# A change to a kernel

A Trainium2 kernel in raw Bass. Each change is traced through the code before it is run; then its result is given, and at the end why.

## The inputs

From the reference program:

~~~python
D_MODEL = 1024
BATCH = 1
SEQ = 256
DEPTH = 2
DEC_BATCH = 8
DEC_SEQ = 1
PAST_LEN = 1024
PAGE_SIZE = 128
CONV_W = D_MODEL // 4
CONV_K = 31
POOL_W = D_MODEL // 4
POOL_WINDOWS = (2, 4, 8, 16)
POOL_GROUPS = len(POOL_WINDOWS)
POOL_GW = POOL_W // POOL_GROUPS
POOL_BUF = max(POOL_WINDOWS) - 1
HEAD_DIM = 64
ATTN_W = D_MODEL - CONV_W - POOL_W
N_HEADS = ATTN_W // HEAD_DIM
N_KV_HEADS = 2
IDX_HEADS = 4
IDX_DIM = 64
INDEX_TOPK = 256
ROPE_THETA = 500000.0
ROPE_FRAC = 4
Q_BLOCK = 128
D_FF = 2816
D_MIX = CONV_W + POOL_W + ATTN_W
NORM_EPS = 1e-6
IN_SPLITS = (2 * CONV_W, POOL_W, ATTN_W, N_KV_HEADS * HEAD_DIM, N_KV_HEADS * HEAD_DIM,
             IDX_HEADS * IDX_DIM, IDX_DIM, IDX_HEADS)
D_IN = sum(IN_SPLITS)
kernel_name = 'hymba_conv_pool_dsa_decoder_step'
~~~

The reference program's inputs, by name, type and shape:

~~~text
x_prompt: float32 [1, 256, 1024]
x_sample: float32 [8, 1, 1024]
cache_k: float32 [2, 80, 128, 2, 64]
cache_v: float32 [2, 80, 128, 2, 64]
cache_kidx: float32 [2, 80, 128, 64]
state_conv: float32 [2, 8, 30, 256]
state_pool: float32 [2, 8, 15, 256]
page_table: int32 [8, 8]
ffn1_norm_pre: float32 [2, 1024]
ffn1_w_gate: float32 [2, 1024, 2816]
ffn1_w_up: float32 [2, 1024, 2816]
ffn1_w_down: float32 [2, 2816, 1024]
ffn1_norm_post: float32 [2, 1024]
mix_norm_pre: float32 [2, 1024]
w_in: float32 [2, 1024, 1860]
conv_dw: float32 [2, 31, 256]
conv_dw_bias: float32 [2, 256]
conv_ln_gain: float32 [2, 256]
conv_ln_bias: float32 [2, 256]
conv_pw: float32 [2, 256, 256]
pool_w: float32 [2, 4, 64, 64]
pool_scale: float32 [2, 256]
w_out: float32 [2, 1024, 1024]
mix_norm_post: float32 [2, 1024]
ffn2_norm_pre: float32 [2, 1024]
ffn2_w_gate: float32 [2, 1024, 2816]
ffn2_w_up: float32 [2, 1024, 2816]
ffn2_w_down: float32 [2, 2816, 1024]
ffn2_norm_post: float32 [2, 1024]
~~~

## The kernel

This version passes the check below. Parts that the changes do not touch are left out, as marked.

~~~python
from contextlib import ExitStack
import numpy as np
import concourse.bass as bass
from concourse import mybir
F32, F32R, I32 = mybir.dt.float32, mybir.dt.float32r, mybir.dt.int32
AL = mybir.AluOpType
ACT = mybir.ActivationFunctionType
AX = mybir.AxisListType
D, DFF, DEPTH = 1024, 2816, 2
NP, NB = 256, 8
NT = NP + NB
KD, KF = D // 128, DFF // 128
HD, NH, IH = 64, 8, 4
PAGE, NPG = 128, 8
PAST = PAGE * NPG
TOPK_P, TOPK_S = 64, 256
CK, PB = 31, 15
EPS = 1e-6
SCALE = HD ** -0.5
# ... lines 20 to 24 left out
RAW, SPLIT, KV = 6, 3, 4
TAIL = 3
PRE1, POST1, PREM, POSTM, PRE2, POST2, PRE1N = (8 * i for i in range(7))
DW = 56
DWB, LNG, LNB, PSC = DW + 2 * CK, DW + 2 * CK + 2, DW + 2 * CK + 4, DW + 2 * CK + 6
NPAR = PSC + 2
C_ID, C_PERM, C_DUP, C_DUPP, C_SWAP, C_ONE = (128 * i for i in range(6))
C_COS = 768
C_SIN = C_COS + NT
C_CNT = C_SIN + NT
C_CA0 = C_CNT + 2 * NT
C_CA1 = C_CA0 + 128
# ... lines 37 to 39 left out
NCONST = C_OWN + 128
# ... lines 41 to 44 left out
BIG = 1e30
TAKEN = -2e38
SIGNALS = dict(
# ... lines 48 to 50 left out
    x_hi=24, x_lo=24, sq_pre=24, mm_pre=24, rms_pre=3, rstd=3,
    chunk=15, perm=8, rope=8, wi_t=1, wi_mask=1, wi_x=1, wi_w=1, swap=1, lq=1,
    idx_p=4, idx_relu=4, v_t=1, v_nat=1, count=8, digit=8, conv_s=1, idx_d=1, idx_dr=1, idx_s=1, idx_x=1, pool_c=1,
    mask_p=1, mask_s=1, la=1,
# ... lines 55 to 61 stand in the diff
)
FIRST = dict(y_new=8, w_hi=3, w_lo=3, x_hi=8, x_lo=8, sq_pre=8, mm_pre=8, rms_pre=1, rstd=1,
             unit_done=1, gs=1, us=1, mid=1, h_lo=1)
def build(nc, xT, wts, par, cst, ptab, digits, kT, vC, kxT, scT, spT,
          yT, okT, ovT, okiT, ocP, ocS, opP, opS):
    ctx = ExitStack()
    with ctx:
        at = [nc.sbuf_base + 64 - nc.sbuf_base % 64]
        def place(name, shape, dt, where=at):
            n = 4 * int(np.prod(shape[1:]))
            t = nc.alloc_sbuf_tensor_at(name, shape, dt, offset=where[0])
            where[0] += -(-n // 32) * 32
            assert where[0] <= nc.sbuf_usable_end, (name, where[0])
            return t
# ... lines 76 to 83 left out
        vx = place("vx", [128, NB - KV, PAST], F32, vx_at)
# ... lines 85 to 87 left out
        h_hi = place("h_hi", [128, KF, NT], F32R)
        s1_end = at[0]
        s2 = [at[0] + 4 * KD * NT]
        h_lo = place("h_lo", [128, KF, NT], F32R)
# ... lines 92 to 99 left out
        rstd = place("rstd", [128, NT], F32)
        junk = place("junk", [128, 8], F32)
        pars = place("pars", [128, NPAR], F32)
        con = place("con", [128, NCONST], F32)
        tab = place("tab", [1, NB * NPG], I32)
        epsb = place("epsb", [128, 2], F32)
# ... lines 106 to 110 left out
        cpart = place("cpart", [128, 4, 2 * NP], F32, s_dg)
# ... lines 112 to 117 left out
        osb = place("osb", [128, 2, 128], F32)
# ... lines 119 to 126 left out
        ak = place("ak", [128, NT], F32, s1)
        av = place("av", [128, NT], F32, s1)
        X = place("X", [128, NS], F32, s1)
        crs = place("crs", [128, NT], F32, s1)
# ... lines 131 to 134 left out
        wk1 = place("wk1", [128, 256], F32, s2)
        wk0 = place("wk0", [128, 128], F32, s2)
# ... lines 137 to 142 left out
        wi = place("wi", [128, 2, IH], F32)
# ... lines 144 to 149 stand in the diff
        radi = place("radi", [128, 3 + len(SHIFTS)], I32)
        bias = place("bias", [128, 384], F32)
        bias1, bias0 = bias[:, 0:256], bias[:, 256:384]
# ... lines 153 to 155 left out
        pT = place("pT", [128, 2, 384], F32, s_kx)
        psm = place("psm", [128, PAST + 1], F32, s_kx)
        smx = place("smx", [128, 4], F32)
        pTs = place("pTs", [128, NPG, 64], F32, s_kx)
        stack = place("stack", [128, 32], F32)
        dg = place("dg", [128, 64], F32)
        t2 = place("t2", [128, NH, NB], F32)
        ms = place("ms", [128, 4, NB], F32)
        cv = place("cv", [128, 2, NT], F32)
        cg = place("cg", [128, 2, NT], F32)
        cacc = place("cacc", [128, 2, NT], F32, s_gs)
        csq = place("csq", [128, 2, NT], F32, s_sq)
        ctmp = place("ctmp", [128, 2, NB, CK], F32)
        cp_hi = place("cp_hi", [128, 2, NT], F32R, s_gs)
        cp_lo = place("cp_lo", [128, 2, NT], F32R, s_gs)
        xp = place("xp", [128, 2, NT], F32, s_sq)
# ... lines 172 to 174 left out
        pl_hi = place("pl_hi", [128, 2, NT], F32R, s_sq)
        pl_lo = place("pl_lo", [128, 2, NT], F32R)
        assert s_kx[0] <= kx_end and s_gs[0] <= gs_end and s_sq[0] <= s_gs0
        PS = ctx.enter_context(nc.psum_tensor("PS", [128, 8, 512], F32))
        sem = {n: ctx.enter_context(nc.semaphore(n)) for n in SIGNALS}
        raw_full = [ctx.enter_context(nc.semaphore(f"raw_full{i}")) for i in range(RAW)]
# ... lines 181 to 187 stand in the diff
            for n in ("setup", "inputs", "tables", "pars_full", "kx_full", "state_full", "stored"))
        block = ctx.enter_context(nc.Block())
        ident = con[:, C_ID:C_ID + 128]
# ... lines 191 to 197 stand in the diff
        @block.sync
        def _(sp):
            def unit(n, i=0):
                if not isinstance(i, int) or n >= RAW:
                    sp.wait_ge(sem["w_hi"], i * RAW + (n - RAW + 1))
                    sp.wait_ge(sem["w_lo"], i * RAW + (n - RAW + 1))
                src = wts[n] if isinstance(i, int) else \
                    wts[bass.ds(i * RAW + n, 1)].rearrange("a p n -> p (a n)")
                sp.dma_start(raw[:, n % RAW, :], src).then_inc(raw_full[n % RAW], 16)
            def page(n):
                return sp.value_load(tab[0:1, n:n + 1] if isinstance(n, int) else tab[0:1, bass.ds(n, 1)], min_val=0, max_val=kT.shape[1] - 1)
# ... lines 209 to 232 left out
            for L in range(DEPTH):
# ... lines 234 to 259 left out
                sp.wait_ge(sem["unit_done"], at_layer(L, "unit_done", U_MIX + N_IN - 1))
                first_values(L, 0, places)
# ... lines 262 to 267 stand in the diff
                    unit(n)
                n = L * UNITS + U_FFN2
                last = (L + 1) * UNITS + (RAW if L + 1 < DEPTH else TAIL)
                with sp.Fori(0, (last - n) // RAW) as i:
# ... lines 272 to 275 left out
            for i, d in enumerate(ORDER):
                sp.wait_ge(sem["h_new"], at_layer(DEPTH - 1, "h_new", SIGNALS["h_new"] - KD + i + 1))
                sp.dma_start(yT[:, d, :], h[:, d, :]).then_inc(result, 16)
            sp.wait_ge(result, KD * 16)
        def raw_ready(e, L, u, i=0):
            e.wait_ge(raw_full[u % RAW], L * (16 * UNITS // RAW) + i * 16 + 16 * (u // RAW + 1))
        def split_free(e, L, u, i=0):
            e.wait_ge(sem["unit_done"], at_layer(L, "unit_done", i * RAW + (u - SPLIT + 1)))
        @block.scalar
        def _(act):
            def split(L, u, i=0, first=False):
                raw_ready(act, L, u, i)
                if not first:
                    split_free(act, L, u, i)
                act.activation(w_hi[:, u % SPLIT, :], raw[:, u % RAW, :], ACT.Copy).then_inc(sem["w_hi"], 1)
            def warm(i, func):
                act.activation(junk[:, i:i + 1], epsb[:, 0:1], func)
# ... lines 293 to 327 left out
                    act.activation(out, us[:, f % 3, :], ACT.Copy).then_inc(sem["h_hi"], 1)
# ... lines 329 to 344 left out
            def mixer(L):
                u0 = U_MIX
                def tanh(c):
                    act.wait_ge(sem["chunk"], at_layer(L, "chunk", 5 + 2 * c))
                    act.activation(cg[:, c, :], cg[:, c, :], ACT.Tanh, scale=0.5).then_inc(sem["tanh"], 1)
# ... lines 350 to 376 left out
                act.activation(X[:, PAST:], PS[:, 6, 0:1], ACT.Copy).then_inc(sem["idx_x"], 1)
# ... lines 378 to 381 left out
                act.activation(vn[:, :, :], PS[:, 6, 128:384].rearrange(
                    "p (a b) -> p a b", a=2), ACT.Copy).then_inc(sem["v_nat"], 1)
                for m in range(12, 18):
# ... lines 385 to 404 stand in the diff
                        for b, (lo, hi) in enumerate(((0, 256), (256, 384))):
                            t = sp_[:, j % 2, a, lo:hi]
                            ins = act.activation(t, t, ACT.Exp, scale=SCALE,
# ... lines 408 to 458 stand in the diff
            act.wait_ge(inputs, 48)
            act.wait_ge(setup, 1)
            for u in range(TAIL):
                act.wait_ge(raw_full[u], 16)
                act.activation(w_hi[:, u, :], raw[:, u, :], ACT.Copy).then_inc(sem["w_hi"], 1)
            for d in ORDER:
                act.activation(x_hi[:, d, :], h[:, d, :], ACT.Copy,
                               scale=pars[:, PRE1 + d:PRE1 + d + 1]).then_inc(sem["x_hi"], 1)
                act.activation(sq[:, d, :], h[:, d, :], ACT.Square).then_inc(sem["sq_pre"], 1)
            act.wait_ge(sem["mm_pre"], KD)
            act.activation(rstd[:, :], PS[:, 7, 0:NT], ACT.Sqrt, scale=1.0 / D,
                           bias=epsb[:, 0:1]).then_inc(sem["rms_pre"], 1)
# ... lines 471 to 478 left out
        def _(dve):
            tt, ts, stt = dve.tensor_tensor, dve.tensor_scalar, dve.scalar_tensor_tensor
            def split(L, u, i=0):
                raw_ready(dve, L, u, i)
                split_free(dve, L, u, i)
                dve.wait_ge(sem["w_hi"], L * UNITS + i * RAW + (u + 1))
                tt(w_lo[:, u % SPLIT, :], raw[:, u % RAW, :],
                    w_hi[:, u % SPLIT, :].bitcast(F32), AL.subtract).then_inc(sem["w_lo"], 1)
# ... lines 487 to 492 left out
            def step(L, ins):
                steps[0] += 1
                ins.then_inc(sem["step"], 1)
                return steps[0]
            def after(L, k):
                dve.wait_ge(sem["step"], at_layer(L, "step", k))
# ... lines 499 to 514 left out
                dve.reciprocal(rstd[:, :], rstd[:, :]).then_inc(sem["rstd"], 1)
# ... lines 516 to 523 left out
                    dve.wait_ge(sem["h_lo"], at_layer(L, "h_lo", i * 3 + (f0 + max(f - 2, 0))))
                    tt(us[:, f % 3, :], PS[:, 2 * (f % 3) + 1, 0:NT], rstd[:, :], AL.mult).then_inc(sem["us"], 1)
                def lo(f, k, i=0):
                    dve.wait_ge(sem["h_hi"], at_layer(L, "h_hi", i * 3 + (f0 + f + 1)))
# ... lines 528 to 531 left out
                    tt(out, us[:, f % 3, :], hi.bitcast(F32), AL.subtract).then_inc(sem["h_lo"], 1)
                dve.wait_ge(sem["rstd"], at_layer(L, "rstd", n))
# ... lines 534 to 550 left out
            def mixer(L):
# ... lines 552 to 557 left out
                    ins.then_inc(sem["chunk"], 1)
# ... lines 559 to 569 left out
                    dve.wait_ge(sem["tanh"], at_layer(L, "tanh", c + 1))
# ... lines 571 to 573 left out
                    stt(stc[:, c, :, CK - 1], cg[:, c, NP:], 1.0, cv[:, c, NP:], AL.add, AL.mult).then_inc(sem["glu"], 1)
# ... lines 575 to 582 left out
                def top8():
                    for work, top in ((wk1, best), (wk0, best0)):
                        dve.max(top[:, :], work[:, :])
                    dve.drain()
                    for work, top in ((wk1, best), (wk0, best0)):
                        dve.match_replace(work[:, :], top[:, :], work[:, :], TAKEN)
                    dve.drain()
# ... lines 590 to 607 left out
                def digit(i):
                    dve.wait_ge(sem["digit"], at_layer(L, "digit", i + 1))
                    unit = 2.0 ** SHIFTS[i]
                    linked(ts(found, PS[:, 6, 448 + i:449 + i], unit if SHIFTS[i] else 0.5, -unit, AL.mult, AL.add))
                    if i < len(SHIFTS) - 1:
                        tt(trial, found, radi[:, i + 1:i + 2], AL.bitwise_or)
                    linked(tt(prefix, prefix, found, AL.bitwise_or))
                    if i < len(SHIFTS) - 1:
                        linked(tt(trial, trial, prefix, AL.bitwise_or))
# ... lines 617 to 619 left out
                    .then_inc(sem["stack"], 1)
                dve.wait_ge(sem["rstd"], at_layer(L, "rstd", 1))
# ... lines 622 to 672 left out
                ins.then_inc(sem["conv_s"], 1)
# ... lines 674 to 694 left out
                digit(4)
# ... lines 696 to 704 stand in the diff
                for j in range(4):
# ... lines 706 to 714 left out
                for g in range(4):
                    rows, w = slice(64 * (g % 2), 64 * (g % 2) + 64), 2 << g
                    ins = dve.tensor_reduce(pw[rows, g // 2, NP:], stp[rows, g // 2, :, PB + 1 - w:], AX.X, AL.add)
# ... lines 718 to 731 stand in the diff
                        dve.wait_ge(sem["p_t"], at_layer(L, "p_t", 2 * j - 2))
                    s = sp_[:, j % 2, :, :]
                    linked(tt(s, PS[:, 2:4, 0:384], bias[:, :].unsqueeze(1).to_broadcast([128, 2, 384]), AL.add))
                    dve.tensor_reduce(spm[:, j % 2, 0:4:2], s[:, :, 0:256], AX.X, AL.max)
                    k = step(L, dve.tensor_reduce(spm[:, j % 2, 1:4:2], s[:, :, 256:384], AX.X, AL.max))
                    after(L, k)
                    ts(spm[:, j % 2, :], spm[:, j % 2, :], -SCALE, None, AL.mult).then_inc(sem["s_masked"], 1)
                def norm(j):
                    dve.wait_ge(sem["p_exp"], at_layer(L, "p_exp", j + 1))
                    after(L, step(L, dve.reciprocal(sps[:, j % 2, :], sps[:, j % 2, :])))
                    for b, (lo, hi) in enumerate(((0, 256), (256, 384))):
                        t = sp_[:, j % 2, :, lo:hi]
                        ins = tt(t, t, sps[:, j % 2, b:4:2].unsqueeze(2).to_broadcast([128, 2, hi - lo]), AL.mult)
                    ins.then_inc(sem["p_norm"], 1)
# ... lines 746 to 753 left out
                def chosen(ranked):
                    after(L, ranked)
                    linked(stt(ties[:, :], ties[:, :], room, equal[:, :], AL.is_le, AL.mult))
# ... lines 757 to 783 stand in the diff
                    AL.mult, AL.add)
# ... lines 785 to 824 stand in the diff
            dve.memset(LA[:, :], 0.0).then_inc(sem["unit_done"], 1)
            for t, name in ((LQ, "gs"), (gp, "us"), (pp, "mid"), (osb, "h_lo")):
# ... lines 827 to 829 left out
            dve.memset(epsb[:, 1:2], 4 * EPS).then_inc(setup, 1)
# ... lines 831 to 841 left out
            dve.reciprocal(rstd[:, :], rstd[:, :]).then_inc(sem["rstd"], 1)
# ... lines 843 to 854 left out
                dve.sem_inc(sem["step"], SIGNALS["step"] - steps[0])
        @block.tensor
        def _(pe):
            def three(out, w, cols, hi, lo, start, stop):
                pe.matmul(out, w_hi[:, w, cols], hi, start=start, stop=False)
                pe.matmul(out, w_hi[:, w, cols], lo, start=False, stop=False)
                return pe.matmul(out, w_lo[:, w, cols], hi, start=False, stop=stop)
            def split_ready(L, u, i=0):
                pe.wait_ge(sem["w_lo"], L * UNITS + i * RAW + (u + 1))
            def col(k):
                return slice(128 * k, 128 * k + 128)
# ... lines 866 to 913 left out
                    pe.wait_ge(sem["h_lo"], at_layer(L, "h_lo", i * 6 + (f0 + k + 1)))
# ... lines 915 to 934 left out
            def mixer(L):
# ... lines 936 to 939 left out
                        pe.wait_ge(sem["chunk"], at_layer(L, "chunk", m - 1))
# ... lines 941 to 943 left out
                    pe.wait_ge(sem["chunk"], at_layer(L, "chunk", m + 1))
# ... lines 945 to 950 left out
                def digit(i):
                    pe.wait_ge(sem["count"], at_layer(L, "count", i + 1))
                    pe.matmul(PS[:, 6, 448 + i:449 + i], con[:, C_OWN:C_OWN + 128], rad[:, 1:2],
                              start=True, stop=True).then_inc(sem["digit"], 1)
# ... lines 955 to 967 left out
                        ins.then_inc(sem["conv"], 1)
                def fold():
                    pe.wait_ge(sem["c_part"], at_layer(L, "c_part", 4))
                    for i in range(4):
                        ins = pe.matmul(PS[32 * i:32 * i + 32, 7, :], stack[:, :], cpart[:, i, :],
                                        start=True, stop=True)
                    ins.then_inc(sem["c_fold"], 1)
# ... lines 975 to 1023 left out
                pe.wait_ge(sem["glu"], at_layer(L, "glu", 2))
                pe.wait_ge(sem["diag"], at_layer(L, "diag", 2))
                pe.wait_ge(sem["idx_relu"], at_layer(L, "idx_relu", 4))
                pe.wait_ge(sem["chunk"], at_layer(L, "chunk", 9))
                pe.wait_ge(sem["idx_x"], at_layer(L, "idx_x", 1))
# ... lines 1029 to 1058 stand in the diff
                        pe.wait_ge(sem["la"], at_layer(L, "la", 1))
                        pe.wait_ge(sem["idx_x"], at_layer(L, "idx_x", 1))
                    for q in range(KV):
                        pe.wait_ge(kv_full[q], L * 384 + 128 * (s + 1))
                    for c in range(2):
                        for q in range(KV):
                            ins = pe.matmul(PS[32 * q:32 * q + 32, 4 + c, :], queries(s, q),
                                            kv[:, q, 512 * c:512 * c + 512], start=(s == 0), stop=(s == 1))
                            if c == 1:
                                ins.then_inc(sem["k_used"], 1)
                def scores(j):
                    if j == 0:
                        pe.wait_ge(sem["rope"], at_layer(L, "rope", 8))
                    else:
                        pe.wait_ge(sem["s_masked"], at_layer(L, "s_masked", j))
                    for a in range(2):
                        rows = slice(64 * a, 64 * a + 64)
                        pe.matmul(PS[:, 2 + a, 0:256], aq[rows, j, 128:256], ak[rows, 0:256], start=True, stop=True)
# ... lines 1077 to 1140 stand in the diff
                    source = kv if s else vx
# ... lines 1142 to 1177 stand in the diff
                half_out(0, False).then_inc(sem["unit_done"], 1)
# ... lines 1179 to 1198 left out
        def _(pool):
# ... lines 1200 to 1226 left out
            with pool.Fori(0, DEPTH) as L:
# ... lines 1228 to 1235 left out
                pool.wait_ge(sem["glu"], at_layer(L, "glu", 2))
# ... lines 1237 to 1239 left out
                pool.wait_ge(sem["stack"], at_layer(L, "stack", 1))
                pool.wait_ge(sem["idx_d"], at_layer(L, "idx_d", 1))
                for c in range(2):
                    pool.tensor_tensor(dgw[:, c, :, :],
                                       stack[:, :].unsqueeze(1).to_broadcast([128, CK, 32]),
                                       pars[:, DW + CK * c:DW + CK * c + CK].unsqueeze(2).to_broadcast([128, CK, 32]),
                                       AL.mult).then_inc(sem["diag"], 1)
                pool.wait_ge(sem["rope"], at_layer(L, "rope", 4))
                pool.wait_ge(sem["chunk"], at_layer(L, "chunk", 9))
                pool.dma_start(out(okT), ak[:, :]).then_inc(stored, 16)
# ... lines 1250 to 1261 stand in the diff
                total_of = lambda o, a, b: pool.tensor_tensor(o, a, b, AL.add)
# ... lines 1263 to 1307 left out
        rows = slice(64 * (g % 2), 64 * (g % 2) + 64)
# ... lines 1309 to 1333 left out
    mixed = np.concatenate([np.arange(512)] + [512 + o - 768 for o in order[9:13]])
# ... lines 1335 to 1352 left out
    col = lambda v: v.reshape(-1, 128).T
# ... lines 1354 to 1366 left out
        kT=a["cache_k"].reshape(DEPTH, n_phys, PAGE, 128).transpose(0, 1, 3, 2),
        vC=a["cache_v"].reshape(DEPTH, n_phys, PAGE, 128),
# ... lines 1369 to 1393 left out
~~~

## The check

Each version is built for the chip and then run in the instruction-level simulator with its race detector on. The run must end, and the outputs must be finite and agree with the reference within bounds. A version can fail by a data race, a semaphore race, a deadlock, NaN or inf, wrong values, a read of memory that it has not written, or a refusal by the build. The simulator fills memory that was never written with NaN and refuses most reads of bytes that still belong to an earlier tile.

## Change 1, to the kernel above

~~~diff
--- before.py
+++ after.py
@@ -55,7 +55,7 @@
     s_p=4, s_masked=4, p_exp=4, p_norm=4, p_t=8, p_tc=8, o_p=4, o_hi=4, o_lo=4,
     s_s=1, s_smax=1, p_sexp=1, p_snorm=1, p_st=1, p_stc=1, k_used=8, v_used=2, o_sc=1, o_st=1, o_ms=1,
     o_shi=1, o_slo=1, dg=1,
-    tanh=2, glu=2, stack=1, diag=2, conv=1, c_part=4, c_fold=1, conv_p=1, c_sum=1, c_cent=1, c_sq=1, c_var=1, c_rms=1, c_norm=1, c_silu=1,
+    tanh=2, glu=2, stack=1, diag=2, conv=1, c_part=4, c_fold=1, conv_p=1, c_sum=1, c_cent=1, c_sq=1, c_var=1, c_rms=1, c_norm=1, c_half=1, c_tanh=1, c_silu=1,
     c_hi=1, c_lo=1, c_out=1, c_ohi=1, c_olo=1,
     pool_x=1, pool_y=1, pl_hi=1, pl_lo=1, pl_ohi=1, pl_olo=1,
     step=400, pstep=60, astep=40,
@@ -144,6 +144,7 @@
         w4 = place("w4", [128, 4, 32], F32)
         wx = place("wx", [128, 128], F32)
         kn = place("kn", [128, 4], F32)
+        half_ln = place("half_ln", [128, 4], F32)
         best = place("best", [128, 8], F32)
         best0 = place("best0", [128, 8], F32)
         rad = place("rad", [128, 8], F32)
@@ -181,7 +182,6 @@
         kv_full = [ctx.enter_context(nc.semaphore(f"kv_full{i}")) for i in range(KV)]
         result = ctx.enter_context(nc.semaphore("result"))
         vx_full = ctx.enter_context(nc.semaphore("vx_full"))
-        vx_late = ctx.enter_context(nc.semaphore("vx_late"))
         layout = ctx.enter_context(nc.semaphore("layout"))
         setup, inputs, tables, pars_full, kx_full, state_full, stored = (
             ctx.enter_context(nc.semaphore(n))
@@ -191,7 +191,7 @@
         own_rows = ident.rearrange("p (q t h) -> p h q t", q=4, t=4)[:, :, :, 0:2]
         heads = lambda t: t.rearrange("p (h q s) -> p h q s", h=NH, q=4)
         ones = con[:, C_ONE:C_ONE + 128]
-        CONV_BANKS = (3, 4, 5, 7)
+        CONV_BANKS = (3, 7, 0, 1)
         def at_layer(L, name, k):
             return L * SIGNALS[name] + (k + FIRST.get(name, 0))
         ffn_loop = (KF - 1) // 3
@@ -262,6 +262,11 @@
                 for q in range(KV):
                     batch(kT, L, q, places[2 * q + 1], "k_used", q + 1)
                 first_values(L, 1, places)
+                with sp.Fori(0, NPG) as g:
+                    for q in (2, 3):
+                        sp.dma_start(vx[:, q, bass.ds(g * PAGE, PAGE)],
+                                     vC[L, bass.ds(page(g + 2 * q * NPG), 1)].rearrange("b p n -> (b p) n")) \
+                            .then_inc(vx_full, 16)
                 for q in range(KV):
                     batch(vC, L, q, places[2 * q + 1], "k_used", KV + q + 1)
                 for n in range(end, L * UNITS + U_FFN2):
@@ -385,20 +390,28 @@
                     split(L, u0 + m)
                     if 13 <= m < 17:
                         rope(aq[:, m - 13, :], 2)
-                    if m == 15:
-                        act.wait_ge(sem["conv"], at_layer(L, "conv", 1))
-                        for i, bank in enumerate(CONV_BANKS):
-                            act.activation(cpart[:, i, :], PS[:, bank, :], ACT.Copy).then_inc(sem["c_part"], 1)
                 act.wait_ge(sem["chunk"], at_layer(L, "chunk", 15))
                 for c in range(2):
                     act.activation(pp[:, c, PB:], xp[:, c, 0:NP], ACT.Copy)
                     ins = act.activation(stp[:, c, :, PB], xp[:, c, NP:], ACT.Copy)
                 ins.then_inc(sem["pool_c"], 1)
+                act.wait_ge(sem["conv"], at_layer(L, "conv", 1))
+                for i, bank in enumerate(CONV_BANKS):
+                    act.activation(cpart[:, i, :], PS[:, bank, :], ACT.Copy).then_inc(sem["c_part"], 1)
                 act.wait_ge(sem["c_fold"], at_layer(L, "c_fold", 1))
                 for c in range(2):
                     ins = act.activation(cacc[:, c, 0:NP], PS[:, 7, NP * c:NP * c + NP], ACT.Identity,
                                          bias=pars[:, DWB + c:DWB + c + 1])
                 ins.then_inc(sem["conv_p"], 1)
+                warm(0, ACT.Sqrt)
+                act.wait_ge(sem["c_cent"], at_layer(L, "c_cent", 1))
+                act.activation(csq[:, :, :], cacc[:, :, :], ACT.Square).then_inc(sem["c_sq"], 1)
+                act.wait_ge(sem["c_var"], at_layer(L, "c_var", 1))
+                act.activation(crs[:, :], PS[:, 1, 0:NT], ACT.Sqrt, scale=1.0 / 256, bias=epsb[:, 0:1]).then_inc(sem["c_rms"], 1)
+                warm(6, ACT.Exp)
+                act.wait_ge(sem["s_smax"], at_layer(L, "s_smax", 1))
+                act.activation(psm[:, :], psm[:, :], ACT.Exp, scale=SCALE,
+                               bias=smx[:, 1:2], accum_out=smx[:, 2:3]).then_inc(sem["p_sexp"], 1)
                 def exps(j):
                     act.wait_ge(sem["s_masked"], at_layer(L, "s_masked", j + 1))
                     for a in range(2):
@@ -408,51 +421,60 @@
                                                  bias=spm[:, j % 2, 2 * a + b:2 * a + b + 1],
                                                  accum_out=sps[:, j % 2, 2 * a + b:2 * a + b + 1])
                     ins.then_inc(sem["p_exp"], 1)
-                exps(0)
-                for j in range(4):
-                    if j < 3:
-                        exps(j + 1)
+                def heads_in(j):
                     for a in range(2):
                         act.wait_ge(sem["p_t"], at_layer(L, "p_t", 2 * j + a + 1))
                         if j:
                             act.wait_ge(sem["o_p"], at_layer(L, "o_p", j))
-                        act.activation(pT[:, a, :], PS[:, (7, 0)[a], 0:384], ACT.Copy).then_inc(sem["p_tc"], 1)
+                        act.activation(pT[:, a, :], PS[:, (7, 5)[a], 0:384], ACT.Copy).then_inc(sem["p_tc"], 1)
+                def heads_hi(j):
                     act.wait_ge(sem["o_p"], at_layer(L, "o_p", j + 1))
-                    act.activation(h_hi[:, 4 + j, 0:NP], PS[:, 1, 0:NP], ACT.Copy).then_inc(sem["o_hi"], 1)
-                act.wait_ge(sem["c_cent"], at_layer(L, "c_cent", 1))
-                act.activation(csq[:, :, :], cacc[:, :, :], ACT.Square).then_inc(sem["c_sq"], 1)
-                act.wait_ge(sem["s_smax"], at_layer(L, "s_smax", 1))
-                act.activation(psm[:, :], psm[:, :], ACT.Exp, scale=SCALE,
-                               bias=smx[:, 1:2], accum_out=smx[:, 2:3]).then_inc(sem["p_sexp"], 1)
-                act.wait_ge(sem["c_var"], at_layer(L, "c_var", 1))
-                act.activation(crs[:, :], PS[:, 1, 0:NT], ACT.Sqrt, scale=1.0 / 256, bias=epsb[:, 0:1]).then_inc(sem["c_rms"], 1)
+                    act.activation(h_hi[:, 4 + j, 0:NP], PS[:, 6, 0:NP], ACT.Copy).then_inc(sem["o_hi"], 1)
+                exps(0)
                 act.wait_ge(sem["p_st"], at_layer(L, "p_st", 1))
-                act.activation(pTs[:, :, :].rearrange("p c (q r) -> p c q r", q=4),
-                               PS[:, 6:8, :].rearrange("p a b -> p (a b)").rearrange(
-                                   "p (c q x) -> p c q x", c=NPG, q=4)[:, :, :, 0:16], ACT.Copy).then_inc(sem["p_stc"], 1)
+                for k, bank in enumerate((0, 4)):
+                    ins = act.activation(pTs[:, 4 * k:4 * k + 4, :].rearrange("p c (q r) -> p c q r", q=4),
+                                         PS[:, bank, :].rearrange("p (c q x) -> p c q x", c=4, q=4)[:, :, :, 0:16],
+                                         ACT.Copy)
+                ins.then_inc(sem["p_stc"], 1)
+                exps(1)
+                heads_in(0)
+                heads_hi(0)
                 act.wait_ge(sem["c_norm"], at_layer(L, "c_norm", 1))
-                for c in range(2):
-                    ins = act.activation(cacc[:, c, :], cacc[:, c, :], ACT.Silu,
-                                         scale=pars[:, LNG + c:LNG + c + 1], bias=pars[:, LNB + c:LNB + c + 1])
-                ins.then_inc(sem["c_silu"], 1)
+                act.wait_ge(sem["c_half"], at_layer(L, "c_half", 1))
+                for c in range(2):
+                    ins = act.activation(cacc[:, c, :], cacc[:, c, :], ACT.Identity,
+                                         scale=half_ln[:, c:c + 1], bias=half_ln[:, 2 + c:3 + c])
+                ins.then_inc(sem["c_tanh"], 1)
+                act.wait_ge(sem["c_tanh"], at_layer(L, "c_tanh", 1))
+                act.activation(csq[:, :, :], cacc[:, :, :], ACT.Tanh).then_inc(sem["c_tanh"], 1)
+                exps(2)
+                act.wait_ge(sem["v_used"], at_layer(L, "v_used", 2))
+                for q in range(4):
+                    ins = act.activation(osb[32 * q:32 * q + 8, :, :], PS[32 * q:32 * q + 8, 4, 0:256].rearrange(
+                        "p (a b) -> p a b", a=2), ACT.Copy)
+                ins.then_inc(sem["o_sc"], 1)
+                heads_in(1)
                 act.wait_ge(sem["c_silu"], at_layer(L, "c_silu", 1))
                 act.activation(cp_hi[:, :, :], cacc[:, :, :], ACT.Copy).then_inc(sem["c_hi"], 1)
+                heads_hi(1)
+                exps(3)
                 act.wait_ge(sem["pool_y"], at_layer(L, "pool_y", 1))
                 act.activation(pl_hi[:, :, :], pw[:, :, :], ACT.Copy).then_inc(sem["pl_hi"], 1)
+                act.wait_ge(sem["o_ms"], at_layer(L, "o_ms", 1))
+                act.activation(h_hi[:, 4:8, NP:], ms[:, :, :], ACT.Copy).then_inc(sem["o_shi"], 1)
                 act.wait_ge(sem["c_out"], at_layer(L, "c_out", 1))
-                act.activation(h_hi[:, 0:2, :], PS[:, 4:6, 0:NT], ACT.Copy).then_inc(sem["c_ohi"], 1)
+                act.activation(h_hi[:, 0:2, :], PS[:, 0:2, 0:NT], ACT.Copy).then_inc(sem["c_ohi"], 1)
+                heads_in(2)
                 act.wait_ge(sem["unit_done"], at_layer(L, "unit_done", u0 + N_IN))
                 for c in range(2):
-                    ins = act.activation(h_hi[:, 2 + c, :], PS[:, 6 + c, 0:NT], ACT.Copy,
+                    ins = act.activation(h_hi[:, 2 + c, :], PS[:, c, 0:NT], ACT.Copy,
                                          scale=pars[:, PSC + c:PSC + c + 1])
                 ins.then_inc(sem["pl_ohi"], 1)
-                act.wait_ge(sem["v_used"], at_layer(L, "v_used", 2))
-                for q in range(4):
-                    ins = act.activation(osb[32 * q:32 * q + 8, :, :], PS[32 * q:32 * q + 8, 2:4, 0:128], ACT.Copy)
-                ins.then_inc(sem["o_sc"], 1)
+                heads_hi(2)
+                heads_in(3)
+                heads_hi(3)
                 split(L, u0 + 18)
-                act.wait_ge(sem["o_ms"], at_layer(L, "o_ms", 1))
-                act.activation(h_hi[:, 4:8, NP:], ms[:, :, :], ACT.Copy).then_inc(sem["o_shi"], 1)
                 warm(0, ACT.Sqrt)
                 for m in range(19, 25):
                     split(L, u0 + m)
@@ -696,9 +718,7 @@
                 count(5)
                 for c in range(2):
                     dve.wait_ge(sem["unit_done"], at_layer(L, "unit_done", u0 + 13 + c + 1))
-                    p = PS[:, (13 + c) % 2, 0:NT]
-                    tt(xp[:, c, :], p, rstd[:, :], AL.mult).then_inc(sem["chunk"], 1)
-                    split(L, u0 + 16 + c)
+                    tt(xp[:, c, :], PS[:, (13 + c) % 2, 0:NT], rstd[:, :], AL.mult).then_inc(sem["chunk"], 1)
                 dve.wait_ge(sem["rope"], at_layer(L, "rope", 8))
                 blocks = LA[:, :].rearrange("p (s x) -> p s x", s=2)[:, :, 0:128].rearrange(
                     "p s (q h) -> p s q h", q=4)
@@ -718,14 +738,8 @@
                 ins.then_inc(sem["pool_x"], 1)
                 digit(6)
                 count(7)
-                top8()
-                top8()
-                a = step(L, ts(bias1[:, :], wk1[:, :], TAKEN / 2, -BIG, AL.is_gt, AL.mult))
-                b = step(L, ts(bias0[:, :], wk0[:, :], TAKEN / 2, -BIG, AL.is_gt, AL.mult))
-                after(L, a)
-                step(L, tt(bias1[:, :], bias1[:, :], con[:, C_CA1:C_CA1 + 256], AL.add))
-                after(L, b)
-                after(L, step(L, tt(bias0[:, :], bias0[:, :], con[:, C_CA0:C_CA0 + 128], AL.add)))
+                split(L, u0 + 16)
+                split(L, u0 + 17)
                 def masked(j):
                     dve.wait_ge(sem["s_p"], at_layer(L, "s_p", j + 1))
                     if j >= 2:
@@ -757,27 +771,24 @@
                     return step(L, stt(Z[:, :], Z[:, :], -1.0, ties[:, :], AL.add, AL.add))
                 def heads_out(j):
                     dve.wait_ge(sem["o_hi"], at_layer(L, "o_hi", j + 1))
-                    tt(h_lo[:, 4 + j, 0:NP], PS[:, 1, 0:NP],
+                    tt(h_lo[:, 4 + j, 0:NP], PS[:, 6, 0:NP],
                         h_hi[:, 4 + j, 0:NP].bitcast(F32), AL.subtract).then_inc(sem["o_lo"], 1)
-                masked(0)
+                ts(half_ln[:, :], pars[:, LNG:LNG + 4], 0.5, None, AL.mult).then_inc(sem["c_half"], 1)
                 above()
-                masked(1)
-                norm(0)
                 ranked = equals()
-                norm(1)
-                masked(2)
-                selected = chosen(ranked)
-                heads_out(0)
-                norm(2)
-                masked(3)
-                heads_out(1)
-                norm(3)
-                heads_out(2)
-                heads_out(3)
+                top8()
+                top8()
                 dve.wait_ge(sem["c_sum"], at_layer(L, "c_sum", 1))
                 for c in range(2):
                     ins = stt(cacc[:, c, :], PS[:, 1, 0:NT], -1.0 / 256, cacc[:, c, :], AL.mult, AL.add)
                 ins.then_inc(sem["c_cent"], 1)
+                selected = chosen(ranked)
+                a = step(L, ts(bias1[:, :], wk1[:, :], TAKEN / 2, -BIG, AL.is_gt, AL.mult))
+                b = step(L, ts(bias0[:, :], wk0[:, :], TAKEN / 2, -BIG, AL.is_gt, AL.mult))
+                after(L, a)
+                step(L, tt(bias1[:, :], bias1[:, :], con[:, C_CA1:C_CA1 + 256], AL.add))
+                after(L, b)
+                biased = step(L, tt(bias0[:, :], bias0[:, :], con[:, C_CA0:C_CA0 + 128], AL.add))
                 after(L, selected)
                 dve.wait_ge(sem["s_s"], at_layer(L, "s_s", 1))
                 stt(psm[:, 0:PAST], Z[:, 0:PAST], BIG, PS[:, 4:6, :].rearrange("p a b -> p (a b)"),
@@ -785,40 +796,55 @@
                 linked(stt(psm[:, PAST:], Z[:, PAST:], BIG, PS[:, 6, 0:1], AL.mult, AL.add))
                 linked(dve.reduce_max(smx[:, 0:1], psm[:, :], AX.X))
                 ts(smx[:, 1:2], smx[:, 0:1], -SCALE, None, AL.mult).then_inc(sem["s_smax"], 1)
+                after(L, biased)
+                masked(0)
                 dve.wait_ge(sem["p_sexp"], at_layer(L, "p_sexp", 1))
                 after(L, step(L, dve.reciprocal(smx[:, 3:4], smx[:, 2:3])))
                 ts(psm[:, :], psm[:, :], smx[:, 3:4], None, AL.mult).then_inc(sem["p_snorm"], 1)
                 dve.wait_ge(sem["p_snorm"], at_layer(L, "p_snorm", 1))
                 ts(heads(dg[:, :]), own_rows, psm[:, PAST:], None, AL.mult).then_inc(sem["dg"], 1)
+                masked(1)
+                norm(0)
                 dve.wait_ge(sem["c_rms"], at_layer(L, "c_rms", 1))
                 linked(dve.reciprocal(crs[:, :], crs[:, :]))
                 for c in range(2):
                     ins = tt(cacc[:, c, :], cacc[:, c, :], crs[:, :], AL.mult)
                 ins.then_inc(sem["c_norm"], 1)
+                masked(2)
+                norm(1)
+                heads_out(0)
+                dve.wait_ge(sem["c_tanh"], at_layer(L, "c_tanh", 2))
+                stt(cacc[:, :, :], csq[:, :, :], 1.0, cacc[:, :, :], AL.add, AL.mult).then_inc(sem["c_silu"], 1)
+                masked(3)
+                norm(2)
                 dve.wait_ge(sem["c_hi"], at_layer(L, "c_hi", 1))
                 tt(cp_lo[:, :, :], cacc[:, :, :], cp_hi[:, :, :].bitcast(F32), AL.subtract).then_inc(sem["c_lo"], 1)
+                heads_out(1)
                 dve.wait_ge(sem["pl_hi"], at_layer(L, "pl_hi", 1))
                 tt(pl_lo[:, :, :], pw[:, :, :], pl_hi[:, :, :].bitcast(F32), AL.subtract).then_inc(sem["pl_lo"], 1)
-                dve.wait_ge(sem["c_ohi"], at_layer(L, "c_ohi", 1))
-                tt(h_lo[:, 0:2, :], PS[:, 4:6, 0:NT], h_hi[:, 0:2, :].bitcast(F32), AL.subtract).then_inc(sem["c_olo"], 1)
-                dve.wait_ge(sem["pl_ohi"], at_layer(L, "pl_ohi", 1))
-                for c in range(2):
-                    ins = stt(h_lo[:, 2 + c, :], PS[:, 6 + c, 0:NT], pars[:, PSC + c:PSC + c + 1],
-                              h_hi[:, 2 + c, :].bitcast(F32), AL.mult, AL.subtract)
-                ins.then_inc(sem["pl_olo"], 1)
-                split(L, u0 + 18)
                 dve.wait_ge(sem["o_st"], at_layer(L, "o_st", 1))
-                after(L, step(L, tt(t2[:, :, :], PS[:, 3, 256:320].rearrange("p (a b) -> p a b", a=NH),
+                after(L, step(L, tt(t2[:, :, :], PS[:, 4, 256:320].rearrange("p (a b) -> p a b", a=NH),
                                     av[:, NP:].unsqueeze(1).to_broadcast([128, NH, NB]), AL.mult)))
                 for half in range(2):
                     rows = slice(64 * half, 64 * half + 64)
-                    old = PS[rows, 7, 0:256].rearrange("p (s q r) -> p r q s", s=2, q=4)
+                    old = PS[rows, 4, 0:256].rearrange("p (s q r) -> p r q s", s=2, q=4)
                     pairs = lambda t: t.rearrange("p r (q s) -> p r q s", s=2)
                     ins = tt(pairs(ms[rows, :, :]), old[:, 4 * half:4 * half + 4, :, :],
                              pairs(t2[rows, 4 * half:4 * half + 4, :]), AL.add)
                 ins.then_inc(sem["o_ms"], 1)
+                norm(3)
+                dve.wait_ge(sem["c_ohi"], at_layer(L, "c_ohi", 1))
+                tt(h_lo[:, 0:2, :], PS[:, 0:2, 0:NT], h_hi[:, 0:2, :].bitcast(F32), AL.subtract).then_inc(sem["c_olo"], 1)
                 dve.wait_ge(sem["o_shi"], at_layer(L, "o_shi", 1))
                 tt(h_lo[:, 4:8, NP:], ms[:, :, :], h_hi[:, 4:8, NP:].bitcast(F32), AL.subtract).then_inc(sem["o_slo"], 1)
+                heads_out(2)
+                dve.wait_ge(sem["pl_ohi"], at_layer(L, "pl_ohi", 1))
+                for c in range(2):
+                    ins = stt(h_lo[:, 2 + c, :], PS[:, c, 0:NT], pars[:, PSC + c:PSC + c + 1],
+                              h_hi[:, 2 + c, :].bitcast(F32), AL.mult, AL.subtract)
+                ins.then_inc(sem["pl_olo"], 1)
+                heads_out(3)
+                split(L, u0 + 18)
                 for m in range(19, 25):
                     split(L, u0 + m)
             dve.memset(w4[:, :, :].rearrange("p a b -> p (a b)"), 0.0)
@@ -1029,30 +1055,25 @@
                 for b in range(2):
                     ins = pe.transpose(PS[:, 6, 128 + 128 * b:256 + 128 * b], av[:, 128 * b:128 * b + 128], ident)
                 ins.then_inc(sem["v_t"], 1)
-                taps(0, 2)
                 pe.wait_ge(sem["v_nat"], at_layer(L, "v_nat", 1))
                 digit(0)
                 unit(10)
                 pe.wait_ge(sem["rope"], at_layer(L, "rope", 4))
                 perm(9, 2)
-                taps(2, 2)
                 digit(1)
                 unit(11)
                 pe.wait_ge(sem["rope"], at_layer(L, "rope", 5))
                 perm(10, 2)
-                taps(4, 2)
                 digit(2)
                 unit(12)
                 pe.wait_ge(sem["rope"], at_layer(L, "rope", 6))
                 perm(11, 2)
-                taps(6, 2)
                 digit(3)
                 unit(13)
                 pe.wait_ge(sem["rope"], at_layer(L, "rope", 7))
                 perm(12, 2)
                 digit(4)
                 unit(14)
-                fold()
                 queries = lambda s, q: LA[:, 128 * s + 32 * q:128 * s + 32 * q + 32]
                 def keys(s):
                     if s == 0:
@@ -1077,64 +1098,28 @@
                         ins = pe.matmul(PS[:, 2 + a, 256:384], aq[rows, j, 0:128], ak[rows, 0:128],
                                         start=True, stop=True)
                     ins.then_inc(sem["s_p"], 1)
-                digit(5)
-                keys(0)
-                digit(6)
-                digit(7)
-                scores(0)
-                scores(1)
-                for j in range(4):
+                def softmax_t(j):
                     pe.wait_ge(sem["p_norm"], at_layer(L, "p_norm", j + 1))
                     for a in range(2):
                         if j:
                             pe.wait_ge(sem["p_tc"], at_layer(L, "p_tc", 2 * j - 1 + a))
-                        elif a == 0:
-                            pe.wait_ge(sem["conv_p"], at_layer(L, "conv_p", 1))
-                        else:
-                            pe.wait_ge(sem["chunk"], at_layer(L, "chunk", 15))
                         p = sp_[:, j % 2, a, :]
                         for n, c in enumerate((256, 0, 128)):
-                            ins = pe.transpose(PS[:, (7, 0)[a], 128 * n:128 * n + 128], p[:, c:c + 128], ident)
+                            ins = pe.transpose(PS[:, (7, 5)[a], 128 * n:128 * n + 128], p[:, c:c + 128], ident)
                         ins.then_inc(sem["p_t"], 1)
-                    if j < 2:
-                        scores(j + 2)
-                    if j == 2:
-                        keys(1)
+                def mixed(j):
                     if j:
                         pe.wait_ge(sem["o_lo"], at_layer(L, "o_lo", j))
                     for a in range(2):
                         pe.wait_ge(sem["p_tc"], at_layer(L, "p_tc", 2 * j + a + 1))
-                        out = PS[64 * a:64 * a + 64, 1, :]
+                        out = PS[64 * a:64 * a + 64, 6, :]
                         pe.matmul(out[:, 0:256], vn[:, 0, 64 * a:64 * a + 64], pT[:, a, 0:256], start=True, stop=False)
                         ins = pe.matmul(out[:, 128:256], vn[:, 1, 64 * a:64 * a + 64], pT[:, a, 256:384],
                                         start=False, stop=True)
                     ins.then_inc(sem["o_p"], 1)
-                for b in range(NB):
-                    q, s = b // 2, b % 2
-                    ins = pe.matmul(PS[32 * q:32 * q + 32, 6, 0:1], queries(s, q), ak[:, NP + b:NP + b + 1],
-                                    start=(s == 0), stop=(s == 1))
-                ins.then_inc(sem["s_s"], 1)
-                pe.wait_ge(sem["conv_p"], at_layer(L, "conv_p", 1))
-                pe.wait_ge(sem["conv_s"], at_layer(L, "conv_s", 1))
-                pe.wait_ge(sem["o_lo"], at_layer(L, "o_lo", 4))
-                for c in range(2):
-                    ins = pe.matmul(PS[:, 1, 0:NT], ones, cacc[:, c, :], start=(c == 0), stop=(c == 1))
-                ins.then_inc(sem["c_sum"], 1)
-                pe.wait_ge(sem["c_sq"], at_layer(L, "c_sq", 1))
-                for c in range(2):
-                    ins = pe.matmul(PS[:, 1, 0:NT], ones, csq[:, c, :], start=(c == 0), stop=(c == 1))
-                ins.then_inc(sem["c_var"], 1)
-                pe.wait_ge(sem["dg"], at_layer(L, "dg", 1))
-                pe.matmul(PS[:, 3, 256:320], ones, dg[:, :], start=True, stop=True)
-                for c in range(NPG):
-                    ins = pe.transpose(PS[:, 6 + c // 4, 128 * (c % 4):128 * (c % 4) + 128],
-                                       psm[:, 128 * c:128 * c + 128], ident)
-                ins.then_inc(sem["p_st"], 1)
-                pe.wait_ge(sem["p_stc"], at_layer(L, "p_stc", 1))
                 def values(s):
                     if s == 0:
-                        pe.wait_ge(vx_full, L * (16 * 2 * NPG) + 16 * 2 * NPG)
-                        pe.wait_ge(vx_late, L * (16 * 2 * NPG) + 16 * 2 * NPG)
+                        pe.wait_ge(vx_full, L * (16 * 4 * NPG) + 16 * 4 * NPG)
                     else:
                         for q in range(KV):
                             pe.wait_ge(kv_full[q], L * 384 + 256 + 128)
@@ -1142,36 +1127,79 @@
                     for c in range(NPG):
                         for q in range(KV):
                             at = 16 * q + 8 * s
-                            ins = pe.matmul(PS[32 * q:32 * q + 8, 2 + s, 0:128], pTs[:, c, at:at + 8],
+                            ins = pe.matmul(PS[32 * q:32 * q + 8, 4, 128 * s:128 * s + 128], pTs[:, c, at:at + 8],
                                             source[:, q, 128 * c:128 * c + 128], start=(c == 0), stop=(c == NPG - 1))
                     ins.then_inc(sem["v_used"], 1)
+                digit(5)
+                pe.wait_ge(sem["chunk"], at_layer(L, "chunk", 15))
+                keys(0)
+                taps(0, 2)
+                digit(6)
+                taps(2, 2)
+                digit(7)
+                taps(4, 4)
+                fold()
+                scores(0)
+                pe.wait_ge(sem["conv_p"], at_layer(L, "conv_p", 1))
+                pe.wait_ge(sem["conv_s"], at_layer(L, "conv_s", 1))
+                for c in range(2):
+                    ins = pe.matmul(PS[:, 1, 0:NT], ones, cacc[:, c, :], start=(c == 0), stop=(c == 1))
+                ins.then_inc(sem["c_sum"], 1)
+                pe.wait_ge(sem["c_sq"], at_layer(L, "c_sq", 1))
+                for c in range(2):
+                    ins = pe.matmul(PS[:, 1, 0:NT], ones, csq[:, c, :], start=(c == 0), stop=(c == 1))
+                ins.then_inc(sem["c_var"], 1)
+                keys(1)
+                for b in range(NB):
+                    q, s = b // 2, b % 2
+                    ins = pe.matmul(PS[32 * q:32 * q + 32, 6, 0:1], queries(s, q), ak[:, NP + b:NP + b + 1],
+                                    start=(s == 0), stop=(s == 1))
+                ins.then_inc(sem["s_s"], 1)
+                scores(1)
+                pe.wait_ge(sem["dg"], at_layer(L, "dg", 1))
+                for c in range(NPG):
+                    ins = pe.transpose(PS[:, 4 * (c // 4), 128 * (c % 4):128 * (c % 4) + 128],
+                                       psm[:, 128 * c:128 * c + 128], ident)
+                ins.then_inc(sem["p_st"], 1)
+                softmax_t(0)
+                scores(2)
+                pe.wait_ge(sem["p_stc"], at_layer(L, "p_stc", 1))
+                pe.matmul(PS[:, 4, 256:320], ones, dg[:, :], start=True, stop=True)
                 values(0)
+                mixed(0)
+                values(1)
+                softmax_t(1)
+                scores(3)
+                mixed(1)
+                softmax_t(2)
+                pe.wait_ge(sem["o_sc"], at_layer(L, "o_sc", 1))
+                for c in range(2):
+                    ins = pe.transpose(PS[:, 4, 128 * c:128 * c + 128], osb[:, c, :], ident)
+                ins.then_inc(sem["o_st"], 1)
                 split_ready(L, u0 + 15)
                 w = (u0 + 15) % SPLIT
                 pe.wait_ge(sem["c_lo"], at_layer(L, "c_lo", 1))
                 for c in range(2):
                     for k in range(2):
-                        ins = three(PS[:, 4 + c, 0:NT], w, col(2 * k + c), cp_hi[:, k, :], cp_lo[:, k, :],
+                        ins = three(PS[:, c, 0:NT], w, col(2 * k + c), cp_hi[:, k, :], cp_lo[:, k, :],
                                     k == 0, k == 1)
                 ins.then_inc(sem["c_out"], 1)
+                mixed(2)
                 pe.wait_ge(sem["pl_lo"], at_layer(L, "pl_lo", 1))
-                for c in range(2):
-                    ins = three(PS[:, 6 + c, 0:NT], w, col(4 + c), pl_hi[:, c, :], pl_lo[:, c, :], True, True)
+                pe.wait_ge(sem["c_olo"], at_layer(L, "c_olo", 1))
+                for c in range(2):
+                    ins = three(PS[:, c, 0:NT], w, col(4 + c), pl_hi[:, c, :], pl_lo[:, c, :], True, True)
                 ins.then_inc(sem["unit_done"], 1)
-                values(1)
+                softmax_t(3)
+                mixed(3)
                 def half_out(o, first):
                     split_ready(L, u0 + N_IN + o)
                     for k in (range(4) if first else range(4, KD)):
                         ins = three(PS[:, o, 0:NT], (u0 + N_IN + o) % SPLIT, col(k), h_hi[:, k, :], h_lo[:, k, :],
                                     k == 0, k == KD - 1)
                     return ins
-                pe.wait_ge(sem["c_olo"], at_layer(L, "c_olo", 1))
                 pe.wait_ge(sem["pl_olo"], at_layer(L, "pl_olo", 1))
                 half_out(0, True)
-                pe.wait_ge(sem["o_sc"], at_layer(L, "o_sc", 1))
-                for c in range(2):
-                    ins = pe.transpose(PS[:, 7, 128 * c:128 * c + 128], osb[:, c, :], ident)
-                ins.then_inc(sem["o_st"], 1)
                 half_out(1, True)
                 pe.wait_ge(sem["o_lo"], at_layer(L, "o_lo", 4))
                 pe.wait_ge(sem["o_slo"], at_layer(L, "o_slo", 1))
@@ -1250,12 +1278,6 @@
                 pool.dma_start(out(ovT), av[:, :]).then_inc(stored, 16)
                 pool.wait_ge(sem["unit_done"], at_layer(L, "unit_done", U_MIX + N_IN - 1))
                 pool.dma_start(out(okiT), ki[0:64, :]).then_inc(stored, 16)
-                with pool.Fori(0, NPG) as g:
-                    for q in (2, 3):
-                        at = pool.value_load(tab[0:1, bass.ds(g + 2 * q * NPG, 1)], min_val=0, max_val=kT.shape[1] - 1)
-                        pool.dma_start(vx[:, q, bass.ds(g * PAGE, PAGE)],
-                                       vC[bass.ds(L, 1), bass.ds(at, 1)].rearrange("a b p n -> (a b p) n")) \
-                            .then_inc(vx_late, 16)
                 pool.wait_ge(sem["pool_x"], at_layer(L, "pool_x", 1))
                 pool.dma_start(opP[bass.ds(L, 1)].rearrange("a p c k -> p (a c) k"), pp[:, :, NP:]).then_inc(stored, 16)
                 pool.dma_start(out4(opS), stp[:, :, :, 1:]).then_inc(stored, 16)
~~~

### Trace

1. The diff, in order.
- SIGNALS gains `c_half=1, c_tanh=1`, and a buffer `half_ln` [128,4] F32 is added.
- `vx_late` goes. The sync queue loads `vx` for q = 2, 3 and increments `vx_full`.
- `CONV_BANKS` becomes (3, 7, 0, 1), and `taps` and `fold` move later.
- Scalar: the `cpart` copies move and Silu becomes Identity then Tanh. Heads use banks 7, 5 and 6, `pTs` comes from banks 0 and 4, and `osb` from bank 4.
- Vector: bias, centring, softmax and norms are reordered. `half_ln`, a Tanh finish and `split` moves are added.
- Tensor: the code from `digit(5)` to `half_out` is reordered, part of it onto new banks.
- Pool: its `vx` loads are removed.

2. Value loads. Does the `vx_full` count agree? The old waits were 16·2·8 = 256 on each of two semaphores. The moved loop makes 8 trips × 2 q × 16 = 256 on `vx_full`, and the new wait is L·512 + 512. The sum agrees. The removed pool block sat behind `unit_done` at U_MIX + N_IN − 1, and the sync queue waits for the same value before `first_values(L, 0, places)`. Each vx slice q, g goes to its own columns. Closed.

3. Convolution banks. `xp` reads banks 0 and 1 for `chunk` 14 and 15, and PE waits for `chunk` 15 before `taps(0, 2)`. Keys use banks 4 and 5, and digits use bank 6. ACT copies 3, 7, 0, 1 after `conv`, and `fold` waits for `c_part` 4 before writing bank 7. `scores(0)` writes banks 2 and 3 after that same wait. The `c_sum` matmul in bank 1 follows the `c_part` wait, and `c_var` overwrites bank 1 only after `c_sq`, itself after `c_cent`, which ends the DVE read. The body of `taps` and earlier users of bank 7 are partly left out. Nothing printed conflicts.

4. Banks 4 to 7 and 0 later on. DVE reads banks 4, 5 and 6 into `psm`, then reaches `dg`, and PE waits for `dg` before transposing into banks 0 and 4. `softmax_t(0)` writes 7 and 5: bank 7 was released by `conv_p`, bank 5 by `dg`. ACT copies banks 0 and 4 before `p_stc`, and PE waits for that before the bank 4 matmul at 256:320. `values` fills columns 0:256. Each group's start clears only has_written bits, as the Trainium skill's PSUM page states, and the q rows lie in different quadrants, so finished data at 256:320 stays. `v_used` 2 gates the ACT read, and `o_sc` gates the transposes back. `mixed(0)` in bank 6 follows `dg`. `c_out` in banks 0 and 1 follows `c_lo`, hence `c_rms`; the pool output follows `c_olo`; `half_out(0, True)` follows `pl_olo`. These places are ordered.

5. Is there a cycle? ACT waits for `s_smax`, which needs `s_s`; PE gives it after `keys(1)`. DVE runs `masked(0)` before its `p_sexp` wait, then gives `dg`. `masked(1)` needs `scores(1)`, issued before PE waits for `dg`. `norm(0)` needs `exps(0)`, issued before ACT waits for `p_st`. ACT `heads_hi(0)` needs `mixed(0)`, after `values(0)`. `masked(3)` needs `scores(3)`, after `softmax_t(1)`, which needs `norm(1)`, which needs `exps(1)`: all earlier. PE `mixed(1)` needs `heads_in(1)`, after ACT's `v_used` 2 wait, already signalled by `values(1)`. `norm(2)` needs `exps(2)`, before that wait. `o_ms` needs `o_st`, which needs `o_sc`. No cycle appears.

6. New operands. `half_ln` comes from `ts(half_ln[:, :], pars[:, LNG:LNG + 4], 0.5, ...)`: LNG and LNB are adjacent pairs, so columns 0:2 are halved scale and 2:4 halved bias. ACT waits for `c_half` 1. With y = half of the affine value, (tanh y + 1)·y is SiLU. The operands are SBUF fp32 and legal. 16 bytes per partition is small growth.

7. Are the `c_tanh` thresholds right in each layer? `at_layer` returns L · SIGNALS[name] + k + FIRST.get(name, 0). The name is absent from FIRST, and SIGNALS gives 1. The increments are:
- `ins.then_inc(sem["c_tanh"], 1)` on the second Identity;
- `act.activation(csq[:, :, :], cacc[:, :, :], ACT.Tanh).then_inc(sem["c_tanh"], 1)`.
That is two per layer against a stride of 1. Comparable pairs such as `tanh=2` and `glu=2` declare their real counts.
Layer 0: ACT waits for 1, met by Identity; Tanh makes 2; DVE waits for 2. Correct.
Layer 1: the value starts at 2. ACT waits for 1·1 + 1 = 2, already true before Identity runs. DVE waits for 1·1 + 2 = 3, met by Identity alone; Tanh makes 4.

8. Does anything else order those accesses in layer 1? On ACT, Identity writes `cacc` and Tanh directly follows, reading `cacc`, with only the vacuous wait between. The Trainium skill's VectorE page records that a same-engine read after write needs a semaphore, and notes the same stale read for a ScalarE accumulator output, so queue order does not close it. On DVE, `stt(cacc[:, :, :], csq[:, :, :], 1.0, cacc[:, :, :], ...)` may start at 3 while Tanh still writes `csq` and reads `cacc`. The DVE waits before it, `p_exp` 2 and `o_hi` 1, all precede Tanh on ACT. Nothing orders the pair. The printed tail top-up concerns `step`, not `c_tanh`.

9. Is it a semaphore race instead? Both increments come from ACT in issue order, and the thresholds are merely one too low for each past layer. What is left unordered is memory: `cacc` between Identity and Tanh, `csq` and `cacc` between Tanh and DVE. Stale values could follow, but the race detector meets the unordered accesses first.

10. Weighing. Layer 0 is expected to run through, since banks, value loads and waits close. In layer 1 the under-declared `c_tanh` leaves Tanh unordered on every schedule, first against Identity and then against the DVE finish. The forecast is a data race in the convolution's SiLU of the second layer.

Verdict before the run: it fails with a data race (chance of passing: 4 in 100).

### Result

The version failed with a data race.

~~~text
RaceCondition: Single-core race (core 0)
READ(cacc_122) without proper synchronization with prior op WRITE(cacc_122) which is Activation instruction #630, but this READ is only synchronized with Activation instructions through #628.
Prior Instruction I-3724 : ACT Activation wait:S[c_half]>=R[Activation_tmp_3603] out=[dt.float32@cacc_122_set:[[528, 128], [1, 264]]] in=[dt.float32@cacc_122_set:[[528, 128], [1, 264]], dt.float32@half_ln_103_set+2:[[4, 128], [1, 1]], dt.float32@half_ln_103_set:[[4, 128], [1, 1]], 0] func=ActivationFunctionType.Identity 
Current Instruction I-3727 : ACT Activation wait:S[c_tanh]>=R[Activation_tmp_3603] out=[dt.float32@csq_123_set:[[528, 128], [1, 528]]] in=[dt.float32@cacc_122_set:[[528, 128], [1, 528]], 0, 1, 0] func=ActivationFunctionType.Tanh  update:S[c_tanh]++1
~~~

## Trying a fix

Steps 7 and 8 found this fault. The unsynchronized READ of cacc_122 is Tanh I-3727, waiting on c_tanh. The prior WRITE is Identity I-3724, instruction #630, while the READ is synchronized only through #628. A repair must declare the two increments per layer.

~~~diff
--- before.py
+++ after.py
@@ -56,5 +56,5 @@
     s_s=1, s_smax=1, p_sexp=1, p_snorm=1, p_st=1, p_stc=1, k_used=8, v_used=2, o_sc=1, o_st=1, o_ms=1,
     o_shi=1, o_slo=1, dg=1,
-    tanh=2, glu=2, stack=1, diag=2, conv=1, c_part=4, c_fold=1, conv_p=1, c_sum=1, c_cent=1, c_sq=1, c_var=1, c_rms=1, c_norm=1, c_half=1, c_tanh=1, c_silu=1,
+    tanh=2, glu=2, stack=1, diag=2, conv=1, c_part=4, c_fold=1, conv_p=1, c_sum=1, c_cent=1, c_sq=1, c_var=1, c_rms=1, c_norm=1, c_half=1, c_tanh=2, c_silu=1,
     c_hi=1, c_lo=1, c_out=1, c_ohi=1, c_olo=1,
     pool_x=1, pool_y=1, pl_hi=1, pl_lo=1, pl_ohi=1, pl_olo=1,
~~~

With a stride of 2, the second layer's waits become 3 before Tanh and 4 before the vector finish, exactly the counts after the second Identity and after Tanh. The first layer's waits stay at 1 and 2. No buffer or instruction is added. The remaining risk is a second fault hidden by this one, chiefly where bank users or loads in left-out lines meet the new order; the printed waits close. Chance of passing: 80 in 100.

The patched version passed the check.

The pass confirms that a stride of 2 gives order enough in both layers under the check; the patched version was not run on a chip. The patch cures the fault: it makes the existing waits count what they were written to count. It gives up no part of the change, and takes away only the overlap that was the race. The printed lines show no other place with this slip. The try's "must" is too strong: a second semaphore for Tanh, with each of the two declared as 1, would also make the counts agree.

## Why change 1 failed

`at_layer` returns `L * SIGNALS[name] + (k + FIRST.get(name, 0))`, so a declared count from which waits are computed must equal the increments of one layer. The rule comes from the code. The layer term is zero in layer 0, whatever count is declared, which places the report in the second layer. Before the change, one Silu per half of `cacc` did this work, and `c_silu`, declared as 1, was incremented once per layer.

On a chip (not run), the vector finish, a different engine, could start at 3 while Tanh still writes `csq`. The Trainium skill's architecture page calls unsynchronised concurrent access a real hazard, so a chip can be harmed.

The trace in hindsight. The forecast before the run was right, and step 7 decided it. Step 8 named the pair that the message reports.

Step 6 is slightly off in its growth of 16 bytes per partition: `place` rounds each buffer up to a multiple of 32 bytes, so `half_ln` takes 32, which does not affect the result.

Step 3 rested on the left-out body of `taps` and earlier users of bank 7. The pass of the patched version, whose sole difference is the stride, settles under the check the doubts on banks, value loads and cycles in steps 2 to 5. The second pair in step 8, vector against Tanh, is not in the message; the patched version closes it too, by waiting for 4.

To carry over. When a change adds a semaphore whose waits are computed as layer times a declared count, or adds or removes increments of one, count its increments in one layer and compare them with the declared number, then evaluate the waits for the second layer, not just the first.
